# A change to a kernel

A Trainium2 kernel in Tile. Each change is traced through the code before it is run; then its result is given, and at the end why.

## The inputs

From the reference program:

~~~python
D_MODEL = 1024
BATCH = 1
SEQ = 256
DEPTH = 1
D_MIX = D_MODEL
NSA_HEADS = 8
NSA_KV_GROUPS = 2
NSA_HEAD_DIM = 64
NSA_HPG = NSA_HEADS // NSA_KV_GROUPS
CMP_BLOCK = 32
CMP_STRIDE = 16
CMP_HIDDEN = 256
SLC_BLOCK = 64
SLC_TOPK = 8
WINDOW = 512
FORCE_SCORE = 1e4
GLA_HEADS = 4
GLA_DK = 64
GLA_DV = 128
GLA_GATE_RANK = 16
GLA_TAU = 16.0
GLA_CHUNK = 64
ROPE_THETA = 500000.0
ROT_DIM = NSA_HEAD_DIM // 4
D_FF = 2816
CONV_W = 3
EPS = 1e-6
Q_BLOCK = 64
NEG = -1e30
NSA_Q_W = NSA_HEADS * NSA_HEAD_DIM
NSA_KV_W = NSA_KV_GROUPS * NSA_HEAD_DIM
GLA_QK_W = GLA_HEADS * GLA_DK
GLA_V_W = GLA_HEADS * GLA_DV
IN_SPLITS = [NSA_Q_W, 6 * NSA_KV_W, 3 * NSA_HEADS, GLA_QK_W, GLA_QK_W, GLA_V_W, GLA_GATE_RANK, GLA_V_W]
D_IN = sum(IN_SPLITS)
GRID_W = 64
D_CONV = 1024
CONV_WIDTH = 3
N_HEADS = 8
N_KV_HEADS = 2
HEAD_DIM = 128
AXIS_DIM = HEAD_DIM // 2
ROPE_THETA_2 = 10000.0
Q_BLOCK_2 = 128
D_Q = N_HEADS * HEAD_DIM
D_KV = N_KV_HEADS * HEAD_DIM
N_GROUPS = 8
EXPERTS_PER_GROUP = 8
def setup_inputs(seed=0):
    out = dict(first_inputs(seed))
    for name, value in second_inputs(seed + 1).items():
        if name != "x":
            out[name + "_2"] = value
    return out
def setup_inputs(seed=0):
    import zlib
    import numpy as np
    out = dict(_drawn_inputs(seed))
    spreads = {}
    factors = {'nsa_q_norm': 3.837,
     'nsa_k_norm': 4.188,
     'cmp_pos_k': 5.382,
     'norm1_g_2': 2.675,
     'q_norm_g_2': 8.0,
     'k_norm_g_2': 8.0,
     'norm2_g_2': 3.097}
    for name, (base, spread) in spreads.items():
        noise = np.random.default_rng([zlib.crc32(name.encode()), seed]).standard_normal(out[name].shape)
        drawn = base * np.exp(spread * noise) if base else spread * noise
        out[name] = __import__('jax').numpy.asarray(drawn.astype(out[name].dtype))
    for name, factor in factors.items():
        out[name] = (out[name] * factor).astype(out[name].dtype)
    return out
~~~

## The kernel

This version passes the check below. Parts that the changes do not touch are left out, as marked.

~~~python
from contextlib import ExitStack
import numpy as np
import concourse.bass as bass
import concourse.tile as tile
from concourse import mybir
from concourse._compat import with_exitstack
F32 = mybir.dt.float32
F32R = mybir.dt.float32r
BF = mybir.dt.bfloat16
I32 = mybir.dt.int32
AF = mybir.ActivationFunctionType
OP = mybir.AluOpType
AX = mybir.AxisListType
S, D = 256, 1024
EPS = 1e-6
NEG = -1e30
DFF = 2816
NE, DE = 64, 512
SLOTS = 32
RSQRT_MAGIC = float(0x5F3759DF)
def _consts():
    f = np.float32
# ... lines 23 to 33 left out
    def rope(t):
        a = (t.astype(f)[..., None] * inv).astype(f)
        cs, sn = np.cos(a).astype(f), np.sin(a).astype(f)
        return np.concatenate([cs, cs], -1), np.concatenate([-sn, sn], -1)
# ... lines 38 to 55 left out
CST, CLAY = _consts()
# ... lines 57 to 61 left out
PCOLS = _o
# ... lines 63 to 66 left out
RCOLS = _o
def _pack(inp):
    col = lambda a: np.asarray(a).reshape(-1, 128).T
    pe = lambda a: np.asarray(a)[0].reshape(16, 2, 64).transpose(1, 2, 0).reshape(128, 16)
    cw = np.asarray(inp["conv_w"])[0].reshape(3, 44, 128).transpose(2, 1, 0).reshape(128, 132)
    cw2 = np.asarray(inp["conv_w_2"])[0].reshape(3, 8, 128).transpose(2, 1, 0).reshape(128, 24)
    par = np.concatenate([col(inp["attn_norm"]), col(inp["ffn_norm"]), col(inp["norm1_g_2"]), col(inp["norm2_g_2"]),
                          cw, col(inp["conv_b"]), cw2, pe(inp["cmp_pos_k"]), pe(inp["cmp_pos_v"])], 1)
    r = lambda a: np.asarray(a).reshape(-1)
    row = np.concatenate([r(inp["nsa_q_norm"]), r(inp["nsa_k_norm"]), r(inp["gla_out_norm"]), r(inp["q_norm_g_2"]),
                          r(inp["k_norm_g_2"]), r(inp["norm2_g_2"])])[None]
    wg2 = np.concatenate([np.asarray(inp["gla_w_gate2"])[0], np.asarray(inp["gla_b_gate"])], 0)
    return np.ascontiguousarray(par), np.ascontiguousarray(row), np.ascontiguousarray(wg2)
@with_exitstack
def block_kernel(ctx: ExitStack, tc: tile.TileContext, A, out, dbg=None, stop=None):
    nc = tc.nc
    dbg = dbg or {}
    consts = ctx.enter_context(tc.tile_pool(name="consts", bufs=1))
    res = ctx.enter_context(tc.tile_pool(name="res", bufs=1))
    NR = 4
    ring = ctx.enter_context(tc.tile_pool(name="ring", bufs=NR))
    def dump(name, t):
        if name in dbg:
            nc.sync.dma_start(dbg[name], t)
    def load_raw(w, c0, n, name, k0=0, nk=8):
        t = ring.tile([128, nk, n], F32, name=name, tag="w")
        nc.sync.dma_start(t, w[k0 * 128:(k0 + nk) * 128, c0:c0 + n].rearrange("(k p) n -> p k n", p=128))
        return t
    dense = ExitStack()
    hla = dense.enter_context(tc.tile_pool(name="hla", bufs=4))
    xpool = dense.enter_context(tc.tile_pool(name="xpool", bufs=1))
    hlp = [[(hla, 4)], 0]
    def split(src, name, pool=None):
        sh = list(src.shape)
        if pool is None:
# ... lines 102 to 107 left out
            hi = pool.tile(sh, F32R, name=name + "h", tag="hi")
            lo = pool.tile(sh, F32R, name=name + "l", tag="lo")
        else:
            hi = pool.tile(sh, F32R, name=name + "h")
            lo = pool.tile(sh, F32R, name=name + "l")
        nc.scalar.activation(hi, src, AF.Copy)
        nc.vector.tensor_sub(lo, src, hi.bitcast(F32))
        return hi, lo
    def load_k(w, c0, n, name, k0=0, nk=8):
        out_, per = [], 1024 // n
        for k in range(k0, k0 + nk, 2 * per):
            raw = load_raw(w, c0, n, name, k, 2 * per)
            out_ += [(k + j * per, split(raw[:, j * per:(j + 1) * per], name)) for j in range(2)]
        return out_
    def load_c(w, c0, n, name):
        out_ = []
        for c in range(c0, c0 + n, 256):
            raw = load_raw(w, c, 256, name)
            out_ += [split(raw[:, :, j * 128:(j + 1) * 128], name) for j in range(2)]
        return out_
    xres = res.tile([128, 2, D], F32, name="xres")
    h1 = res.tile([128, 2, D], F32, name="h1")
    ident = consts.tile([128, 128], F32, name="ident")
    nc.scalar.dma_start(ident, A["ident"])
    par = consts.tile([128, PCOLS], F32, name="par")
# ... lines 133 to 135 left out
    cst = consts.tile([128, CST.shape[1]], F32, name="cst")
    def cc(k):
        o, n = CLAY[k]
        return cst[:, o:o + n]
    def pp(k):
        o, n = PLAY[k]
        return par[:, o:o + n]
    def rr(k):
        o, n = RLAY[k]
        return row[:, o:o + n]
    identb = consts.tile([128, 128], BF, name="identb")
    negb = consts.tile([128, 128], BF, name="negb")
    cmpb = consts.tile([128, 2, 16], BF, name="cmpb")
    beforeb = consts.tile([128, 128], BF, name="beforeb")
    onesb = consts.tile([128, 128], BF, name="onesb")
    def rsqrt_mean(ss, n, width, name):
        p = ss.shape[0]
        v = small.tile([p, n], F32, name=name + "v")
        nc.vector.tensor_scalar(v, ss, 1.0 / width, EPS, op0=OP.mult, op1=OP.add)
        y = small.tile([p, n], F32, name=name + "y")
        t = small.tile([p, n], F32, name=name + "t")
# ... lines 157 to 162 left out
        return y
    def copy(i, o, a, scale=None):
        if i % 2:
            nc.scalar.activation(o, a, AF.Copy, scale=1.0 if scale is None else scale)
        elif scale is None:
            nc.vector.tensor_copy(o, a)
        else:
            nc.vector.tensor_scalar(o, a, scale, None, op0=OP.mult)
    def gained_T(src, gain, pt_of, xp=None, half=None):
        hi, lo = xp or (xpool.tile([128, 8, S], F32R, name="xh"), xpool.tile([128, 8, S], F32R, name="xl"))
        for k2 in range(4) if half is None else (2 * half, 2 * half + 1):
            pt = pt_of()
            for k in range(2):
# ... lines 176 to 178 left out
            for k in range(2):
                kt = 2 * k2 + k
                p = pt[:, k * 256:k * 256 + 256]
                nc.scalar.activation(hi[:, kt], p, AF.Copy, scale=gain[:, kt:kt + 1])
                nc.vector.scalar_tensor_tensor(lo[:, kt], p, gain[:, kt:kt + 1], hi[:, kt].bitcast(F32),
                                               op0=OP.mult, op1=OP.subtract)
        return hi, lo
    def rstd_of(src, junk, name):
        sh = small.tile([128, 2, 2], F32, name=name + "sh")
        ss = small.tile([128, 2], F32, name=name + "ss")
        for h in range(2):
            for t in range(2):
                s = slice(h * 512, (h + 1) * 512)
                nc.scalar.activation(junk[:, s], src[:, t, s], AF.Square, accum_out=sh[:, h, t:t + 1])
        nc.vector.tensor_add(ss, sh[:, 0], sh[:, 1])
        return rsqrt_mean(ss, 2, D, name)
    def row_of(col, pool, pt_of, name):
        p = pt_of()
        for t in range(2):
            nc.tensor.matmul(p[:, t * 128:(t + 1) * 128], col[:, t:t + 1].to_broadcast([128, 128]), ident, start=True, stop=True)
        r = pool.tile([128, S], F32, name=name)
        nc.vector.tensor_copy(r, p[:, :S])
        return r
    def tokmm(o, xp, t, pieces, first=True, last=True):
        for j, (k0, wp) in enumerate(pieces):
            nk = wp[0].shape[1]
            n = 0
            for a, b in ((0, 0), (1, 0), (0, 1)):
                for k in range(nk):
                    nc.tensor.matmul(o, xp[a][:, k0 + k, t * 128:(t + 1) * 128], wp[b][:, k], start=(first and j == 0 and n == 0),
                                     stop=(last and j == len(pieces) - 1 and n == 3 * nk - 1))
                    n += 1
    def featmm(o, wp, xp, nk=8):
        n = 0
        for a, b in ((0, 0), (1, 0), (0, 1)):
            for k in range(nk):
                nc.tensor.matmul(o, wp[b][:, k], xp[a][:, k], start=(n == 0), stop=(n == 3 * nk - 1))
                n += 1
    TILE = dict(reuse_waits="tile")
    HL1 = 2
    w_in = A["w_in"]
    m1 = ExitStack()
    late = m1.enter_context(tc.tile_pool(name="late", bufs=1))
    small = m1.enter_context(tc.tile_pool(name="small1", bufs=2))
    mix = m1.enter_context(tc.tile_pool(name="mix", bufs=1))
    hlb = m1.enter_context(tc.tile_pool(name="hl1", bufs=HL1))
    hlp[0] = [(hla, 4), (hlb, HL1)]
    psum = m1.enter_context(tc.tile_pool(name="psum1", bufs=1, space=bass.MemoryType.PSUM))
    def pf(name="pf"):
        return psum.tile([128, 512], F32, name=name, tag="f", bufs=3)
    def pc_(name="pc"):
        return psum.tile([128, 512], F32, name=name, tag="c", bufs=2)
    def pt_(name="pt"):
        return psum.tile([128, 512], F32, name=name, tag="t", bufs=2)
    def po_(name="po"):
        return psum.tile([128, 512], F32, name=name, tag="o", bufs=1)
    xp = gained_T(xres, pp("attn_norm"), pf)
    cT = mix.tile([128, 2, S], F32, name="cT", tag="eT", bufs=2)
    pcv = pf()
    for i in range(2):
        raw = ring.tile([128, 8, 128], F32, name="w_cmp", tag="w")
        nc.sync.dma_start(raw, w_in[:, 512 + 128 * i:640 + 128 * i].rearrange("(k p) n -> p k n", p=128))
        featmm(pcv[:, i * 256:(i + 1) * 256], split(raw, "w_cmp"), xp)
    rstd = rstd_of(xres, h1[:, 1], "n1")
    row = mix.tile([128, 640], F32, name="row")
    nc.scalar.dma_start(row, A["row"][:, :640].to_broadcast([128, 640]))
    w_gg = mix.tile([128, 8, 48], F32, name="w_gg")
    nc.gpsimd.memset(w_gg, 0.0)
    nc.scalar.dma_start(w_gg[:, :, 0:24], w_in[:, 1280:1304].rearrange("(k p) n -> p k n", p=128))
    nc.scalar.dma_start(w_gg[:, :, 32:48], w_in[:, 2328:2344].rearrange("(k p) n -> p k n", p=128))
    wg2 = mix.tile([17, 256], F32, name="wg2")
    nc.scalar.dma_start(wg2, A["wg2"])
    w2c = mix.tile([128, 2, 2, 64], F32, name="w2c")
    nc.scalar.dma_start(w2c[:, 0], A["cmp_w2_k"].rearrange("(k p) n -> p k n", p=128))
    nc.scalar.dma_start(w2c[:, 1], A["cmp_w2_v"].rearrange("(k p) n -> p k n", p=128))
    qg = late.tile([128, 2, 8, 64], F32, name="qg", tag="qg_og")
    qsq = h1[:, 0].rearrange("p (t h d) -> p t h d", t=2, h=8)
    kg = mix.tile([128, 2, 4, 64], F32, name="kg", tag="kg_kdk")
    ksqq = mix.tile([128, 2, 4, 64], F32, name="ksqq", tag="ksqq_la")
    vv = mix.tile([128, 2, 4, 64], F32, name="vv")
    gt = mix.tile([128, 2, 8, 3], F32, name="gt")
    pqs = [pf(), pf()]
    wq = load_k(w_in, 0, 512, "w_q")
    nc.sync.dma_start(cst, A["cst"])
    nc.gpsimd.tensor_copy(identb, ident)
    nc.gpsimd.tensor_copy(negb, cc("negm"))
    nc.gpsimd.tensor_copy(cmpb, cc("cmpm").rearrange("p (t n) -> p t n", t=2))
    nc.gpsimd.tensor_copy(beforeb, cc("before"))
    nc.gpsimd.memset(onesb, 1.0)
    for pc in wq:
        for t in range(2):
            tokmm(pqs[t], xp, t, [pc], first=(pc[0] == 0), last=(pc[0] == 6))
    rrow = row_of(rstd, mix, pc_, "rrow1")
    rr2 = rrow[:, None, :].to_broadcast([128, 2, S])
    nc.vector.tensor_mul(cT, pcv.rearrange("p (i t) -> p i t", i=2), rr2)
    for t in range(2):
        pq = pqs[t]
        pq8 = pq.rearrange("p (h d) -> p h d", h=8)
        nc.scalar.activation(qsq[:, t], pq8, AF.Square, scale=rstd[:, t:t + 1])
        nc.vector.scalar_tensor_tensor(qg[:, t], pq8, rstd[:, t:t + 1], rr("qg")[:, None, :].to_broadcast([128, 8, 64]),
                                       op0=OP.mult, op1=OP.mult)
    pks = [pf(), pf()]
    for pc in load_k(w_in, 768, 512, "w_kv"):
        for t in range(2):
            tokmm(pks[t], xp, t, [pc], first=(pc[0] == 0), last=(pc[0] == 6))
    ggp = split(w_gg, "w_gg", pool=mix)
    for t in range(2):
        pk = pks[t]
        pk4 = pk.rearrange("p (b c g d) -> p b c g d", b=2, c=2, g=2)
        nc.scalar.activation(ksqq[:, t].rearrange("p (b g) d -> p b g d", b=2), pk4[:, :, 0], AF.Square, scale=rstd[:, t:t + 1])
        for b in range(2):
            nc.vector.scalar_tensor_tensor(kg[:, t, 2 * b:2 * b + 2], pk4[:, b, 0], rstd[:, t:t + 1],
                                           rr("kg")[:, 64 + 64 * b:128 + 64 * b][:, None, :].to_broadcast([128, 2, 64]),
                                           op0=OP.mult, op1=OP.mult)
        nc.scalar.activation(vv[:, t].rearrange("p (b g) d -> p b g d", b=2), pk4[:, :, 1], AF.Copy, scale=rstd[:, t:t + 1])
    pg = pc_()
    featmm(pg[:48, :S], ggp, xp)
    gl = mix.tile([17, S], F32, name="gl")
    nc.gpsimd.memset(gl, 1.0)
    nc.vector.tensor_mul(gl[:16], pg[32:48, :S], rrow[32:48])
    gr = mix.tile([128, S], F32, name="gr", tag="gr_pcT")
# ... lines 300 to 303 left out
        nc.tensor.transpose(pt[:, t * 128:(t + 1) * 128], gr[:, t * 128:(t + 1) * 128], ident)
    nc.scalar.activation(gt.rearrange("p t h c -> p t (h c)"), pt[:, :256].rearrange("p (t c) -> p t c", t=2)[:, :, :24],
                         AF.Tanh, scale=0.5)
    nc.vector.tensor_scalar(gt, gt, 0.5, 0.5, op0=OP.mult, op1=OP.add)
    nc.vector.tensor_mul(gt[:, :, :, 0], gt[:, :, :, 0], cc("cmpok")[:, :, None].to_broadcast([128, 2, 8]))
    qt = mix.tile([128, 2, S], F32, name="qt")
    kt_ = mix.tile([128, 2, S], F32, name="kt_")
    for i, dst in enumerate((qt, kt_)):
        pq = pf()
        for f, wp in enumerate(load_c(w_in, 1304 + 256 * i, 256, "w_gqk")):
            featmm(pq[:, f * 256:(f + 1) * 256], wp, xp)
        copy(i, dst.rearrange("p f t -> p (f t)"), pq)
    def rope1(x, nh, name):
        a = small.tile([128, 2, nh, 16], F32, name=name + "a", bufs=1)
        b = small.tile([128, 2, nh, 16], F32, name=name + "b", bufs=1)
        co = cc("ropec").rearrange("p (t d) -> p t d", t=2)
        si = cc("ropes").rearrange("p (t d) -> p t d", t=2)
        nc.vector.tensor_mul(a, x[:, :, :, 0:16], co[:, :, None, :].to_broadcast([128, 2, nh, 16]))
        nc.vector.tensor_mul(b[:, :, :, 0:8], x[:, :, :, 8:16], si[:, :, None, 0:8].to_broadcast([128, 2, nh, 8]))
        nc.vector.tensor_mul(b[:, :, :, 8:16], x[:, :, :, 0:8], si[:, :, None, 8:16].to_broadcast([128, 2, nh, 8]))
        nc.vector.tensor_add(x[:, :, :, 0:16], a, b)
    qss = small.tile([128, 16], F32, name="qss")
    nc.vector.tensor_reduce(qss, qsq.rearrange("p t h d -> p (t h) d"), axis=AX.X, op=OP.add)
    qrs = rsqrt_mean(qss, 16, 64, "qr")
    kss = small.tile([128, 8], F32, name="kss2")
    nc.vector.tensor_reduce(kss, ksqq.rearrange("p t h d -> p (t h) d"), axis=AX.X, op=OP.add)
    krs = rsqrt_mean(kss, 8, 64, "kr")
    qg3 = qg.rearrange("p t h d -> p (t h) d")
    nc.vector.tensor_mul(qg3, qg3, qrs[:, :, None].to_broadcast([128, 16, 64]))
    kg3 = kg.rearrange("p t h d -> p (t h) d")
    nc.vector.tensor_mul(kg3, kg3, krs[:, :, None].to_broadcast([128, 8, 64]))
    rope1(qg, 8, "rq")
    rope1(kg, 4, "rk")
    kd = h1[:, 1].rearrange("p (t h u d) -> p t h u d", t=2, h=4, u=2)
    for t in range(2):
        nc.scalar.activation(kd[:, t], kg[:, t][:, :, None, :].to_broadcast([128, 4, 2, 64]), AF.Copy)
    qT = mix.tile([128, 4, S], F32, name="qT")
    kT = mix.tile([128, 4, S], F32, name="kT")
    for t in range(2):
        pt = pt_()
        for p in range(4):
            nc.tensor.transpose(pt[:, p * 128:(p + 1) * 128], qg[:, t, 2 * p:2 * p + 2].rearrange("p a d -> p (a d)"), ident)
        nc.scalar.activation(qT[:, :, t * 128:(t + 1) * 128], pt.rearrange("p (a t) -> p a t", a=4), AF.Copy, scale=0.125)
        pt = pt_()
        for p in range(4):
            nc.tensor.transpose(pt[:, p * 128:(p + 1) * 128], kd[:, t, p].rearrange("p a d -> p (a d)"), ident)
        nc.vector.tensor_copy(kT[:, :, t * 128:(t + 1) * 128], pt.rearrange("p (a t) -> p a t", a=4))
    dump("qT", qT)
    dump("kT", kT)
    sel = mix.tile([128, 2, 2, 64], F32, name="sel")
# ... lines 354 to 357 left out
    tb = mix.tile([128, 2, 16, 2, 16], F32, name="tb", tag="tb_amq")
    nc.gpsimd.memset(tb, 0.0)
    for i, pe in enumerate((pp("pe_k"), pp("pe_v"))):
# ... lines 361 to 363 left out
        cd = late.tile([128, 2, 16, 16], F32, name="cd", tag="cd", bufs=2)
        nc.scalar.activation(cd.rearrange("p g a b -> p (g a b)"), pd, AF.Copy)
        for g in range(2):
            for h in range(2):
# ... lines 368 to 381 left out
    hid = mix.tile([128, 128], F32, name="hid")
# ... lines 383 to 385 left out
    hidT = mix.tile([128, 2, 2, 2, 16], F32, name="hidT")
    nc.vector.tensor_copy(hidT.rearrange("p a b c d -> p (a b c d)"), pt[:, :128])
    hv = mix.tile([128, 2, 2, 4, 16], F32, name="hv")
# ... lines 389 to 396 left out
    vc = mix.tile([128, 8, 64], F32, name="vc")
    vr = small.tile([128, 64], F32, name="vr", bufs=1)
    nc.scalar.activation(vr, pv[:, 0:64], AF.Copy)
    nc.gpsimd.tensor_mul(vc, vr[:, None, :].to_broadcast([128, 8, 64]),
                         cc("hmask")[:, :, None].to_broadcast([128, 8, 64]))
    kc = small.tile([32, 64], F32, name="kc", bufs=1)
    ksq = small.tile([32, 64], F32, name="ksq", bufs=1)
    kss = small.tile([32, 1], F32, name="kss")
# ... lines 405 to 407 left out
    ra = small.tile([32, 16], F32, name="kra")
    rb = small.tile([32, 2, 8], F32, name="krb")
# ... lines 410 to 413 left out
    kcd = small.tile([128, 2, 64], F32, name="kcd", bufs=1)
# ... lines 415 to 418 left out
    kcT = mix.tile([128, 2, 2, 16], F32, name="kcT")
    kct = small.tile([128, 2, 16], F32, name="kct")
# ... lines 421 to 423 left out
    mixh = late.tile([128, 8, S], F32R, name="mixh")
    mixl = late.tile([128, 8, S], F32R, name="mixl")
    def put_mix(k0, n, cols, p):
        nc.scalar.activation(mixh[:, k0:k0 + n, cols], p, AF.Copy)
        nc.vector.tensor_sub(mixl[:, k0:k0 + n, cols], p, mixh[:, k0:k0 + n, cols].bitcast(F32))
    la = mix.tile([128, 2, 256], F32, name="la", tag="ksqq_la")
    py = pf()
    for t in range(2):
        nc.tensor.matmul(py[:, t * 256:(t + 1) * 256], gl[:, t * 128:(t + 1) * 128], wg2, start=True, stop=True)
    e = mix.tile([128, 512], F32, name="gle", tag="eT", bufs=2)
    nc.scalar.activation(e, py, AF.Abs)
    nc.scalar.activation(e, e, AF.Exp, scale=-1.0)
    nc.scalar.activation(e, e, AF.Ln, bias=1.0)
    nc.vector.scalar_tensor_tensor(la.rearrange("p t f -> p (t f)"), py, 0.0, e, op0=OP.min, op1=OP.subtract)
    bT = mix.tile([128, 2, S], F32, name="bT")
    pb_ = pf()
    for f in range(2):
        for t in range(2):
            nc.tensor.matmul(pb_[:, f * 256 + t * 128:f * 256 + (t + 1) * 128], la[:, t, f * 128:(f + 1) * 128], cc("tri"),
                             start=True, stop=True)
    nc.vector.tensor_copy(bT.rearrange("p f t -> p (f t)"), pb_)
    b4 = bT.rearrange("p f (c i) -> p (f c) i", i=64)
    def decays(name, kind):
        e = mix.tile([128, 2, S], F32, name=name, tag="eT", bufs=2)
        src, sc_ = bT, (1.0 if kind == 0 else -1.0) / 16
        if kind == 2:
            nc.gpsimd.tensor_sub(e.rearrange("p f (c i) -> p (f c) i", i=64), b4, b4[:, :, 63:64].to_broadcast([128, 8, 64]))
            src = e
        nc.scalar.activation(e, src, AF.Exp, scale=sc_)
        nc.gpsimd.tensor_mul(e, e, rr2)
        return e
    dec = mix.tile([128, 8], F32, name="dec")
    nc.scalar.activation(dec[:, :, None], b4[:, :, 63:64], AF.Exp, scale=1.0 / 16)
    nc.vector.scalar_tensor_tensor(qt, qt, 0.125, decays("e0", 0), op0=OP.mult, op1=OP.mult)
    kdT = late.tile([128, 2, S], F32, name="kdT", tag="cd", bufs=2)
    nc.vector.tensor_mul(kdT, kt_, decays("e2", 2))
    nc.vector.tensor_mul(kt_, kt_, decays("e1", 1))
    pcT = mix.tile([128, S], F32, name="pcT", tag="gr_pcT")
    ptc = pt_("ptc")
    for t in range(2):
# ... lines 464 to 470 left out
        mx = small.tile([128, 8], F32, name="cmx")
        nc.vector.tensor_reduce(mx, sc3, axis=AX.X, op=OP.max)
        pc = mix.tile([128, 8, 16], F32, name="pc", bufs=2)
        nc.vector.tensor_sub(pc, sc3, mx[:, :, None].to_broadcast([128, 8, 16]))
        nc.scalar.activation(pc, pc, AF.Exp)
        sm = small.tile([128, 8], F32, name="csm")
        nc.vector.tensor_reduce(sm, pc, axis=AX.X, op=OP.add)
        nc.vector.reciprocal(sm, sm)
        nc.vector.tensor_mul(sm, sm, gt[:, t, :, 0])
        nc.vector.tensor_mul(pc, pc, sm[:, :, None].to_broadcast([128, 8, 16]))
        nc.tensor.transpose(ptc[:, t * 128:(t + 1) * 128], pc.rearrange("p h n -> p (h n)"), ident)
    nc.scalar.activation(pcT, ptc[:, :256], AF.Copy)
    kdk = mix.tile([128, 2, 256], F32, name="kdk", tag="kg_kdk")
    pt = pf()
    for t in range(2):
        for f in range(2):
            nc.tensor.transpose(pt[:, t * 256 + f * 128:t * 256 + (f + 1) * 128], kdT[:, f, t * 128:(t + 1) * 128], ident)
    nc.scalar.activation(kdk.rearrange("p t f -> p (t f)"), pt, AF.Copy)
    gv = h1[:, 0].rearrange("p (t v) -> p t v", t=2)
    go = h1[:, 1].rearrange("p (t v) -> p t v", t=2)
    for c0, dst in ((1816, gv), (2344, go)):
        pqs = [pf(), pf()]
        for pc in load_k(w_in, c0, 512, "w_gvo"):
            for t in range(2):
                tokmm(pqs[t], xp, t, [pc], first=(pc[0] == 0), last=(pc[0] == 6))
        for t in range(2):
            pq = pqs[t]
            nc.scalar.activation(dst[:, t], pq, AF.Copy if dst is gv else AF.Silu, scale=rstd[:, t:t + 1])
    st = [None]
    for c in range(3):
        t, hf = divmod(c, 2)
        hs = slice(hf * 64, hf * 64 + 64)
        pd = pf()
        for f in range(2):
            nc.tensor.matmul(pd[:, f * 256:(f + 1) * 256], kdk[hs, t, f * 128:(f + 1) * 128], gv[hs, t, f * 256:(f + 1) * 256],
                             start=True, stop=True)
        s_new = mix.tile([128, 2, 128], F32, name=f"st{c}")
        for f in range(2):
            for a in range(2):
                r = slice(a * 64, a * 64 + 64)
                src = pd[r, f * 256 + a * 128:f * 256 + (a + 1) * 128]
                if c == 0:
                    nc.vector.tensor_copy(s_new[r, f], src)
                else:
                    nc.vector.scalar_tensor_tensor(s_new[r, f], st[c][r, f], dec[r, f * 4 + c:f * 4 + c + 1], src,
                                                   op0=OP.mult, op1=OP.add)
        st.append(s_new)
    og = late.tile([128, 2, 4, 128], F32, name="og", tag="qg_og")
    for t in range(2):
        amq = mix.tile([128, 2, 2, 2, 128], F32, name="amq", tag="tb_amq")
        am, osq = amq[:, 0], amq[:, 1]
        for a in range(2):
            r = slice(a * 64, a * 64 + 64)
            pa = pf()
            for f in range(2):
                nc.tensor.matmul(pa[:, f * 128:(f + 1) * 128], kt_[r, f, t * 128:(t + 1) * 128],
# ... lines 527 to 529 left out
        for a in range(2):
            r = slice(a * 64, a * 64 + 64)
            pa = pf()
            for f in range(2):
                h = 2 * f + a
                o = pa[:, f * 128:(f + 1) * 128]
                nc.tensor.matmul(o, am[:, a, f], gv[:, t, h * 128:(h + 1) * 128], start=True, stop=False, skip_group_check=True)
                for hf in range(2):
                    c = 2 * t + hf
# ... lines 539 to 544 left out
        oss = small.tile([128, 4], F32, name="oss")
        nc.vector.tensor_reduce(oss, osq.rearrange("p f a d -> p (f a) d"), axis=AX.X, op=OP.add)
        ors = rsqrt_mean(oss, 4, 128, "or")
        nc.gpsimd.tensor_mul(go[:, t].rearrange("p (h d) -> p h d", h=4), go[:, t].rearrange("p (h d) -> p h d", h=4),
                             rr("gla_out")[:, None, :].to_broadcast([128, 4, 128]))
        for h in range(4):
            nc.vector.scalar_tensor_tensor(og[:, t, h], og[:, t, h], ors[:, h:h + 1], go[:, t, h * 128:(h + 1) * 128],
                                           op0=OP.mult, op1=OP.mult)
        pt = pf()
        for h in range(4):
            nc.tensor.transpose(pt[:, h * 128:(h + 1) * 128], og[:, t, h], ident)
        put_mix(4, 4, slice(t * 128, (t + 1) * 128), pt.rearrange("p (h t) -> p h t", h=4))
    for p in range(4):
        po = po_()
        for t in range(2):
# ... lines 560 to 572 left out
            for a in range(2):
                h = 2 * p + a
                sc = scs[a]
                mx = small.tile([128, 2], F32, name="smx", bufs=4)
                nc.vector.tensor_reduce(mx, sc.rearrange("p (b k) -> p b k", b=2)[:, :, :nk], axis=AX.X, op=OP.max, negate=True)
                pb = mix.tile([128, 2, 256], F32, name="pb", bufs=2)
                sm = small.tile([128, 2], F32, name="ssm", bufs=4)
# ... lines 580 to 591 left out
                pT = mix.tile([128, 4, 128], F32, name="pT", bufs=2)
                copy(a, pT[:, :nb].rearrange("p a b -> p (a b)"), pt[:, :nb * 128])
                pts.append(pT)
            for i in range(-1, nb):
                for a in range(2):
                    h = 2 * p + a
                    o = po[a * 64:(a + 1) * 64, t * 128:(t + 1) * 128]
                    if i < 0:
                        nc.tensor.matmul(o, vc[:, h], pcT[:, t * 128:(t + 1) * 128], start=True, stop=False,
                                         skip_group_check=True, tile_position=(0, a * 64))
                    else:
                        b, k = divmod(i, t + 1)
                        nc.tensor.matmul(o, vv[:, k, 2 * b + g], pts[a][:, i], start=False, stop=(i == nb - 1),
# ... lines 605 to 607 left out
    dump("mixT", mixh.bitcast(F32))
    accs = [[pf("acc"), pf("acc")], [pf("acc"), pc_("acc")]]
    def add_h1(n):
        for q in range(2):
            for t in range(2):
                c = slice(n * 512 + q * 256, n * 512 + (q + 1) * 256)
                nc.vector.tensor_add(h1[:, t, c], accs[n][t][:, q * 256:(q + 1) * 256], xres[:, t, c])
    for k0 in (4, 0):
        for n in range(2):
            for pc in load_k(A["w_out"], n * 512, 512, "w_out", k0=k0, nk=4):
                for t in range(2):
                    tokmm(accs[n][t], (mixh, mixl), t, [pc], first=(pc[0] == 4), last=(pc[0] == 2))
            if k0 == 0:
                add_h1(n)
    hp = None
    for half in range(2):
        hp = gained_T(h1, pp("ffn_norm"), pt_, hp, half)
    m1.close()
    dump("h1", h1)
    if stop == "mix":
        return dense.close()
    m2 = ExitStack()
    hlb = m2.enter_context(tc.tile_pool(name="hl2", bufs=6, **TILE))
    hlp[0] = [(hlb, 6), (hla, 4)]
    hlp[1] = 0
    small = m2.enter_context(tc.tile_pool(name="small2", bufs=2, **TILE))
    ff = m2.enter_context(tc.tile_pool(name="ff", bufs=1, **TILE))
    wk = m2.enter_context(tc.tile_pool(name="wkf", bufs=4, **TILE))
    psum = m2.enter_context(tc.tile_pool(name="psum2", bufs=1, space=bass.MemoryType.PSUM, **TILE))
    def pf(name="pf"):
        return psum.tile([128, 512], F32, name=name, tag="f", bufs=4)
    cw = pp("conv_w").rearrange("p (c j) -> p c j", j=3)
    cb = pp("conv_b")
    acc = [psum.tile([128, 512], F32, name=f"acc{i}") for i in range(4)]
    NCH = DFF // 128
    LAG = 2
    raws, rawd, gps = {}, {}, {}
    def up_split(ch):
        if ch % 2 == 0:
            raws[ch // 2] = [load_raw(A["w_up"], u * DFF + ch * 128, 256, f"w_up{u}") for u in range(2)]
        c = ch % 2
        return [split(raws[ch // 2][u][:, :, c * 128:(c + 1) * 128], f"w_up{u}") for u in range(2)]
    def down(ch):
        if ch % 2 == 0:
            rawd[0] = load_raw(A["w_down"], 0, D, "w_down", k0=ch, nk=2)
        wd = split(rawd[0][:, ch % 2:ch % 2 + 1], "w_down")
        gp = gps.pop(ch)
        for h in range(2):
            for t in range(2):
                for i, (a, b_) in enumerate(((0, 0), (1, 0), (0, 1))):
                    nc.tensor.matmul(acc[2 * t + h], gp[a][:, t * 128:(t + 1) * 128], wd[b_][:, 0, h * 512:(h + 1) * 512],
                                     start=(ch == 0 and i == 0), stop=(ch == NCH - 1 and i == 2))
    def up_mm(ch, cur):
        pu = pf()
        for kh in range(2):
            for u in range(2):
                for i, (a, b_) in enumerate(((0, 0), (1, 0), (0, 1))):
                    for k in range(4 * kh, 4 * kh + 4):
                        nc.tensor.matmul(pu[:, u * 256:(u + 1) * 256], cur[u][b_][:, k], hp[a][:, k],
                                         start=(kh == 0 and u == 0 and i == 0 and k == 0), stop=(i == 2 and k == 7),
                                         skip_group_check=True)
        return pu
    pus = [up_mm(ch, up_split(ch)) for ch in range(2)]
    rstd = rstd_of(h1, ff.tile([128, D], F32, name="junk2"), "n2")
    rrow = row_of(rstd, ff, pf, "rrow2")
    rr2 = rrow[:, None, :].to_broadcast([128, 2, S])
    nxt = up_split(2)
    for ch in range(NCH):
        if ch < 2:
            pu = pus[ch]
        else:
            cur, nxt = nxt, (up_split(ch + 1) if ch + 1 < NCH else None)
            pu = up_mm(ch, cur)
        v = wk.tile([128, 2, S], F32, name="v")
        nc.vector.tensor_mul(v, pu.rearrange("p (u t) -> p u t", u=2), rr2)
        us = []
        for u in range(2):
            k = u * NCH + ch
            uc = wk.tile([128, S], F32, name=f"uc{u}")
            nc.scalar.activation(uc, v[:, u], AF.Identity, scale=cw[:, k, 2:3], bias=cb[:, k:k + 1])
            nc.vector.scalar_tensor_tensor(uc[:, 1:], v[:, u, :255], cw[:, k, 1:2], uc[:, 1:], op0=OP.mult, op1=OP.add)
            nc.vector.scalar_tensor_tensor(uc[:, 2:], v[:, u, :254], cw[:, k, 0:1], uc[:, 2:], op0=OP.mult, op1=OP.add)
            us.append(uc)
        nc.scalar.activation(us[0], us[0], AF.Silu)
        g = wk.tile([128, S], F32, name="g")
        nc.gpsimd.tensor_mul(g, us[0], us[1])
        gh = wk.tile([128, S], F32R, name="gh")
        gl_ = wk.tile([128, S], F32R, name="gl")
        nc.scalar.activation(gh, g, AF.Copy)
        nc.gpsimd.tensor_sub(gl_, g, gh.bitcast(F32))
        gps[ch] = (gh, gl_)
# ... lines 699 to 703 left out
    for q in range(4):
        for t in range(2):
            s = slice(q * 256, (q + 1) * 256)
            nc.vector.tensor_add(h2[:, t, s], acc[2 * t + q // 2][:, q % 2 * 256:(q % 2 + 1) * 256], h1[:, t, s])
    m2.close()
    dump("h2", h2)
# ... lines 710 to 712 left out
    small = m3.enter_context(tc.tile_pool(name="small3", bufs=2, **TILE))
    mx3 = m3.enter_context(tc.tile_pool(name="m3", bufs=1, **TILE))
    wk = m3.enter_context(tc.tile_pool(name="wk3", bufs=2, **TILE))
    hlb = m3.enter_context(tc.tile_pool(name="hl3", bufs=2, **TILE))
    hlp[0] = [(hlb, 2), (hla, 4)]
    hlp[1] = 0
    psum = m3.enter_context(tc.tile_pool(name="psum3", bufs=1, space=bass.MemoryType.PSUM, **TILE))
    def pf(name="pf"):
        return psum.tile([128, 512], F32, name=name, tag="f", bufs=4)
    def pc_(name="pc"):
        return psum.tile([128, 512], F32, name=name, tag="c", bufs=2)
    def pt_(name="pt"):
        return psum.tile([128, 512], F32, name=name, tag="t", bufs=2)
    w_in2 = A["w_in_2"]
    row2 = wk.tile([128, 2, 128], F32, name="row2", bufs=1)
    nc.scalar.dma_start(row2.rearrange("p a d -> p (a d)"), A["row"][:, 384:640].to_broadcast([128, 256]))
    up = gained_T(h2, pp("norm1"), pf)
    q2 = mx3.tile([128, 2, 8, 128], F32, name="q2", tag="q2_ml")
    k2 = wk.tile([128, 2, 2, 128], F32, name="k2", bufs=1)
    q2s = h1.rearrange("p t (h d) -> p t h d", h=8)
    k2s = wk.tile([128, 2, 2, 128], F32, name="k2s", bufs=1)
    v2 = wk.tile([128, 2, 2, 128], F32, name="v2", bufs=1)
    for j in (2, 0, 1):
        pos = [pf(), pf()]
        for pc in load_k(w_in2, 3072 + 512 * j, 512, "w_qkv"):
            for t in range(2):
                tokmm(pos[t], up, t, [pc], first=(pc[0] == 0), last=(pc[0] == 6))
        if j == 2:
            rstd = rstd_of(h2, wk.tile([128, D], BF, name="junk3", bufs=1), "n3")
        for t in range(2):
            po = pos[t]
            nh = 4 if j < 2 else 2
            p3 = po[:, :nh * 128].rearrange("p (h d) -> p h d", h=nh)
            dst, dsq, h0, g_ = (q2, q2s, 4 * j, 0) if j < 2 else (k2, k2s, 0, 1)
            nc.scalar.activation(dsq[:, t, h0:h0 + nh], p3, AF.Square, scale=rstd[:, t:t + 1])
            nc.vector.scalar_tensor_tensor(dst[:, t, h0:h0 + nh], p3, rstd[:, t:t + 1],
                                           row2[:, g_][:, None, :].to_broadcast([128, nh, 128]), op0=OP.mult, op1=OP.mult)
            if j == 2:
                nc.scalar.activation(v2[:, t].rearrange("p h d -> p (h d)"), po[:, 256:512], AF.Copy, scale=rstd[:, t:t + 1])
    rrow = row_of(rstd, mx3, pf, "rrow3")
    rrow2 = mx3.tile([128, S], F32, name="rrow3sq")
    nc.vector.tensor_mul(rrow2, rrow, rrow)
# ... lines 755 to 757 left out
    qT2 = mx3.tile([128, 8, S], F32, name="qT2", tag="q2_mh")
    kT2 = wk.tile([128, 2, S], F32, name="kT2", bufs=1)
    for x, xs, nh, xT, nm in ((k2, k2s, 2, kT2, "rk2"), (q2, q2s, 8, qT2, "rq2")):
        ss = small.tile([128, 2 * nh], F32, name=nm + "ss")
        nc.vector.tensor_reduce(ss, xs.rearrange("p t h d -> p (t h) d"), axis=AX.X, op=OP.add)
        rs = rsqrt_mean(ss, 2 * nh, 128, nm)
        for t in range(2):
# ... lines 765 to 772 left out
            for h0 in range(0, nh, 4):
# ... lines 774 to 777 left out
                copy(t, xT[:, h0:h0 + n, t * 128:(t + 1) * 128], pt[:, :n * 128].rearrange("p (a t) -> p a t", a=n),
                     scale=None if nh == 2 else 128.0 ** -0.5)
    oh_ = mx3.tile([128, 8, S], F32R, name="oh_")
    ol_ = mx3.tile([128, 8, S], F32R, name="ol_")
    for h in range(8):
        g = h // 4
        sc = pc_()
        pb = wk.tile([128, 2, 256], F32, name="pb2", bufs=2)
        mx = small.tile([128, 2], F32, name="mx2", bufs=4)
        sm = small.tile([128, 2], F32, name="sm2", bufs=4)
# ... lines 788 to 799 left out
        pT = wk.tile([128, 2, 256], F32, name="pT2", bufs=2)
        copy(h, pT.rearrange("p a b -> p (a b)"), pt)
        po = pc_()
        for k in range(2):
            nc.tensor.matmul(po[:, :256], v2[:, k, g], pT[:, k], start=(k == 0), stop=(k == 1))
        nc.scalar.activation(oh_[:, h], po[:, :256], AF.Copy)
        nc.vector.tensor_sub(ol_[:, h], po[:, :256], oh_[:, h].bitcast(F32))
    op_ = (oh_, ol_)
    czh = mx3.tile([128, 8, S], F32R, name="czh")
    czl = mx3.tile([128, 8, S], F32R, name="czl")
    cw2 = pp("conv_w2").rearrange("p (c j) -> p c j", j=3)
    for b in range(4):
        p1s = [pf(), pf()]
        p2 = pf()
        for i, c0 in enumerate((1024, 2048)):
            for c, wp in enumerate(load_c(w_in2, c0 + 256 * b, 256, "w_ccx")):
                featmm(p1s[c][:, i * 256:(i + 1) * 256], wp, up)
        for c, wp in enumerate(load_c(w_in2, 256 * b, 256, "w_cb")):
            featmm(p2[:, c * 256:(c + 1) * 256], wp, up)
        for c in range(2):
            ch = 2 * b + c
            p1 = p1s[c]
            u = wk.tile([128, S], F32, name="cu")
            z = wk.tile([128, S], F32, name="cz")
            nc.vector.tensor_mul(u, p1[:, :256], rrow2)
            nc.vector.tensor_mul(u, p1[:, 256:], u)
            nc.scalar.activation(z, u, AF.Copy, scale=cw2[:, ch, 1:2])
            nc.vector.scalar_tensor_tensor(z[:, 1:], u[:, :255], cw2[:, ch, 0:1], z[:, 1:], op0=OP.mult, op1=OP.add)
            nc.vector.scalar_tensor_tensor(z[:, :255], u[:, 1:], cw2[:, ch, 2:3], z[:, :255], op0=OP.mult, op1=OP.add)
            nc.gpsimd.tensor_mul(z, z, rrow)
            nc.vector.tensor_mul(z, p2[:, c * 256:(c + 1) * 256], z)
            nc.scalar.activation(czh[:, ch], z, AF.Copy)
            nc.gpsimd.tensor_sub(czl[:, ch], z, czh[:, ch].bitcast(F32))
    czp = (czh, czl)
    mh = mx3.tile([128, 8, S], F32R, name="mh", tag="q2_mh")
    ml = mx3.tile([128, 8, S], F32R, name="ml", tag="q2_ml")
    for b in range(4):
        p1s, p2s = [pf(), pf()], [pf(), pf()]
        for i, (w, c0, xin, dst) in enumerate(((w_in2, 4608, up, p1s), (w_in2, 5632, up, p1s), (A["w_conv_out_2"], 0, czp, p2s),
                                               (A["w_attn_out_2"], 0, op_, p2s))):
            for c, wp in enumerate(load_c(w, c0 + 256 * b, 256, f"w_g{i}")):
                featmm(dst[c][:, (i % 2) * 256:(i % 2 + 1) * 256], wp, xin)
        for c in range(2):
            ch = 2 * b + c
            sg = wk.tile([128, 2, S], F32, name="sg")
            nc.vector.tensor_mul(sg, p1s[c].rearrange("p (u t) -> p u t", u=2), rr2)
            nc.scalar.activation(sg, sg, AF.Tanh, scale=0.5)
            nc.gpsimd.tensor_scalar(sg, sg, 0.5, 0.5, op0=OP.mult, op1=OP.add)
            nc.vector.tensor_mul(sg, p2s[c].rearrange("p (u t) -> p u t", u=2), sg)
            m = wk.tile([128, S], F32, name="m")
            nc.gpsimd.tensor_add(m, sg[:, 0], sg[:, 1])
            nc.scalar.activation(mh[:, ch], m, AF.Copy)
            nc.gpsimd.tensor_sub(ml[:, ch], m, mh[:, ch].bitcast(F32))
    h3 = h1
    for n in range(2):
        pos = [pf(), pf()]
        for pc in load_k(A["w_o_2"], n * 512, 512, "w_o"):
            for t in range(2):
                tokmm(pos[t], (mh, ml), t, [pc], first=(pc[0] == 0), last=(pc[0] == 6))
        for t in range(2):
            c = slice(n * 512, (n + 1) * 512)
# ... lines 861 to 867 left out
    ring2 = ctx.enter_context(tc.tile_pool(name="ring2", bufs=NR2, **TILE))
    small = ctx.enter_context(tc.tile_pool(name="small4", bufs=1, **TILE))
    mo = ctx.enter_context(tc.tile_pool(name="mo", bufs=1, **TILE))
    wk = ctx.enter_context(tc.tile_pool(name="wk4", bufs=2, **TILE))
    psum = ctx.enter_context(tc.tile_pool(name="psum4", bufs=1, space=bass.MemoryType.PSUM, **TILE))
    def ps(name="ps"):
        return psum.tile([128, 512], F32, name=name, tag="f", bufs=4)
    n_exp = [0]
    def load_exp(w, k0, nk, name):
        p, tag = (ring, "w") if n_exp[0] % (NR + NR2) < NR else (ring2, "w2")
        n_exp[0] += 1
        n = w.shape[1]
        t = p.tile([128, nk, n], F32, name=name, tag=tag)
        nc.sync.dma_start(t, w[k0 * 128:(k0 + nk) * 128].rearrange("(k p) n -> p k n", p=128))
        return t
    hf = xres
    wr = mo.tile([128, 8, 72], F32, name="wr")
    g2row = wk.tile([128, D], F32, name="g2row", tag="y")
# ... lines 886 to 888 left out
    fT = [wk.tile([128, 8, 128], F32, name="fT", tag="xg") for _ in range(2)]
    for k2 in range(4):
        for t in range(2):
# ... lines 892 to 894 left out
            for k in range(2):
                kt = 2 * k2 + k
                gain = pp("norm2")[:, kt:kt + 1]
                if k:
                    nc.scalar.activation(fT[t][:, kt], pt[:, 128:256], AF.Copy, scale=gain)
                else:
                    nc.vector.tensor_scalar(fT[t][:, kt], pt[:, :128], gain, None, op0=OP.mult)
    rstd = rstd_of(h3, hf[:, 1], "n4")
    lg = mo.tile([128, 2, 72], F32, name="lg")
    for t in range(2):
        po = ps()
        for k in range(8):
            nc.tensor.matmul(po[:, :72], fT[t][:, k], wr[:, k], start=(k == 0), stop=(k == 7))
        nc.vector.tensor_scalar(lg[:, t], po[:, :72], rstd[:, t:t + 1], None, op0=OP.mult)
    for t in range(2):
        nc.vector.scalar_tensor_tensor(hf[:, t], h3[:, t], rstd[:, t:t + 1], g2row, op0=OP.mult, op1=OP.mult)
    dump("lg", lg)
    iota = cc("iota")
# ... lines 913 to 915 left out
    gm = small.tile([128, 2], F32, name="gm")
    goh = small.tile([128, 2, 8], F32, name="goh")
    gix = small.tile([128, 2], F32, name="gix")
# ... lines 919 to 923 left out
    rm = small.tile([128, 2, 64], F32, name="rm")
    top = small.tile([128, 2, 8], F32, name="top")
    tix = small.tile([128, 2, 8], mybir.dt.uint32, name="tix")
    tif = small.tile([128, 2, 2], F32, name="tif")
# ... lines 928 to 935 left out
    E1 = mo.tile([128, 2, 64], F32, name="E1")
    E2 = mo.tile([128, 2, 64], F32, name="E2")
    Em = mo.tile([128, 2, 64], F32, name="Em")
    Eb = mo.tile([128, 2, 64], BF, name="Eb")
# ... lines 940 to 947 left out
    rk = mo.tile([128, 2, 64], F32, name="rk")
# ... lines 949 to 953 left out
    ge = small.tile([128, 2, 8], F32, name="ge")
    nc.vector.tensor_sub(ge, gl8, gm[:, :, None].to_broadcast([128, 2, 8]))
    nc.scalar.activation(ge, ge, AF.Exp)
    pgs = small.tile([128, 2], F32, name="pgs")
    nc.vector.tensor_reduce(pgs, ge, axis=AX.X, op=OP.add)
    we = small.tile([128, 2], F32, name="we")
    nc.vector.tensor_sub(we, top[:, :, 1], top[:, :, 0])
    nc.scalar.activation(we, we, AF.Exp)
    w1_ = small.tile([128, 2], F32, name="w1_")
    nc.vector.scalar_tensor_tensor(w1_, we, 1.0, pgs, op0=OP.add, op1=OP.mult)
    nc.vector.reciprocal(w1_, w1_)
    w2_ = small.tile([128, 2], F32, name="w2_")
    nc.vector.tensor_mul(w2_, we, w1_)
    Wm = mo.tile([128, 2, 64], F32, name="Wm")
# ... lines 968 to 970 left out
    most = mo.tile([128, 1], F32, name="most")
    nc.vector.tensor_reduce(most, pr[:, 128:192], axis=AX.X, op=OP.max)
    most_i = mo.tile([128, 1], I32, name="most_i")
# ... lines 974 to 977 left out
    oacc = [psum.tile([128, 512], F32, name=f"oacc{i}") for i in range(4)]
    for b4_ in range(NE // 4):
        oh = wk.tile([128, 2, 4, 32], F32, name="oh")
# ... lines 981 to 983 left out
        xg = wk.tile([128, 8, 128], F32, name="xg")
# ... lines 985 to 991 left out
        for i in range(4):
# ... lines 993 to 998 left out
            sw = wk.tile([128, 2, 4, 32], F32, name="sw")
# ... lines 1000 to 1005 left out
            swT = wk.tile([128, 2, 128], F32, name="swT")
            nc.scalar.activation(swT.rearrange("p t k -> p (t k)"), pt[:, :256], AF.Copy)
            ph = ps()
            for k in range(8):
# ... lines 1010 to 1014 left out
            a = wk.tile([128, 128], F32, name="a")
            nc.scalar.activation(a, ph[:, 0:128], AF.Silu)
            nc.vector.tensor_mul(a, ph[:, 128:256], a)
            pt = ps()
            nc.tensor.transpose(pt[:, :128], a, ident)
            aT = wk.tile([128, 128], F32, name="aT")
            nc.vector.tensor_copy(aT, pt[:, :128])
            y = wk.tile([128, D], F32, name="y")
# ... lines 1023 to 1037 left out
    with tc.If(most_r > SLOTS):
        ecur = mo.tile([128, 1], F32, name="ecur")
        nc.vector.memset(ecur, 0.0)
        with tc.For_i(0, NE) as e:
            wo = {}
            for src, nk, n in (("w1_2", 4, DE), ("w3_2", 4, DE), ("w2_2", 2, D)):
                wo[src] = [ring2.tile([128, nk, n], F32, name="wo", tag="w2") for _ in range(2)]
# ... lines 1045 to 1047 left out
            rke = wk.tile([128, 2], F32, name="rke")
            wme = wk.tile([128, 2], F32, name="wme")
            jk = wk.tile([128, 64], F32, name="jk")
            for t in range(2):
                for src, dst in ((rk, rke), (Wm, wme)):
                    nc.vector.scalar_tensor_tensor(jk, iota[:, 0:64], ecur, src[:, t], op0=OP.is_equal, op1=OP.mult,
                                                   accum_out=dst[:, t:t + 1])
            nc.vector.tensor_scalar(ecur, ecur, 1.0, None, op0=OP.add)
            for r in range(2):
                nc.vector.tensor_scalar(rke, rke, -float(SLOTS if r == 0 else 128), None, op0=OP.add)
                so = wk.tile([128, 2, 128], F32, name="so", tag="oh")
                sw = wk.tile([128, 2, 128], F32, name="swo", tag="sw")
# ... lines 1060 to 1062 left out
                xg = wk.tile([128, 8, 128], F32, name="xgo", tag="xg")
# ... lines 1064 to 1074 left out
                aa = wk.tile([128, 2, 512], F32, name="ao", tag="y")
# ... lines 1076 to 1086 left out
                swT = wk.tile([128, 2, 128], F32, name="swTo", tag="swT")
                nc.scalar.activation(swT.rearrange("p t k -> p (t k)"), pt[:, :256], AF.Copy)
                for h in range(2):
# ... lines 1090 to 1093 left out
                    y = wk.tile([128, 512], F32, name="yo", tag="y")
# ... lines 1095 to 1101 left out
_BIG = ["x", "w_in", "cmp_w1_k", "cmp_w2_k", "cmp_w1_v", "cmp_w2_v", "w_out", "w_up", "w_down", "w_in_2", "w_conv_out_2",
        "w_attn_out_2", "w_o_2", "w_group_2", "w_router_2", "w1_2", "w3_2", "w2_2"]
def arrays_of(inputs):
    par, row, wg2 = _pack(inputs)
    a = {"ident": np.eye(128, dtype=np.float32), "cst": CST, "par": par, "row": row, "wg2": wg2}
    for n in _BIG:
        v = np.ascontiguousarray(inputs[n])
        a[n] = v.reshape(v.shape[1:])
    return a
def kernel(**inputs):
    import concourse.bacc as bacc
    from concourse.bass_utils import run_bass_kernel_spmd
    arrays = arrays_of(inputs)
    nc = bacc.Bacc("TRN2", target_bir_lowering=False, num_devices=1)
    A = {n: nc.dram_tensor("in_" + n, a.shape, mybir.dt.from_np(a.dtype), kind="ExternalInput").ap() for n, a in arrays.items()}
    out = nc.dram_tensor("out_0_dram", (S, D), F32, kind="ExternalOutput").ap()
    with tile.TileContext(nc) as tc:
        block_kernel(tc, A, out)
    r = run_bass_kernel_spmd(nc, [{"in_" + n: a for n, a in arrays.items()}], core_ids=[0])
    return r.results[0]["out_0_dram"].reshape(1, S, D)
~~~

## The check

Each version is built for the chip and then run in the instruction-level simulator with its race detector on. The run must end, and the outputs must be finite and agree with the reference within bounds. A version can fail by a data race, a semaphore race, a deadlock, NaN or inf, wrong values, a read of memory that it has not written, or a refusal by the build. The simulator fills memory that was never written with NaN and refuses most reads of bytes that still belong to an earlier tile. Tile gives a tile its slot at its first write; tiles of one tag take their slots in the order in which the code first writes them, while other ready work may be reordered; a deadlock over slots is found when the kernel is built.

## Change 1, to the kernel above

~~~diff
--- before.py
+++ after.py
@@ -313,6 +313,16 @@
         for f, wp in enumerate(load_c(w_in, 1304 + 256 * i, 256, "w_gqk")):
             featmm(pq[:, f * 256:(f + 1) * 256], wp, xp)
         copy(i, dst.rearrange("p f t -> p (f t)"), pq)
+    gv = mix.tile([128, 2, 512], F32, name="gv")
+    go = h1[:, 1].rearrange("p (t v) -> p t v", t=2)
+    def gvo(c0, dst, func):
+        pqs = [pf(), pf()]
+        for pc in load_k(w_in, c0, 512, "w_gvo"):
+            for t in range(2):
+                tokmm(pqs[t], xp, t, [pc], first=(pc[0] == 0), last=(pc[0] == 6))
+        for t in range(2):
+            nc.scalar.activation(dst[:, t], pqs[t], func, scale=rstd[:, t:t + 1])
+    gvo(1816, gv, AF.Copy)
     def rope1(x, nh, name):
         a = small.tile([128, 2, nh, 16], F32, name=name + "a", bufs=1)
         b = small.tile([128, 2, nh, 16], F32, name=name + "b", bufs=1)
@@ -435,6 +445,7 @@
     nc.scalar.activation(e, e, AF.Exp, scale=-1.0)
     nc.scalar.activation(e, e, AF.Ln, bias=1.0)
     nc.vector.scalar_tensor_tensor(la.rearrange("p t f -> p (t f)"), py, 0.0, e, op0=OP.min, op1=OP.subtract)
+    gvo(2344, go, AF.Silu)
     bT = mix.tile([128, 2, S], F32, name="bT")
     pb_ = pf()
     for f in range(2):
@@ -486,16 +497,6 @@
         for f in range(2):
             nc.tensor.transpose(pt[:, t * 256 + f * 128:t * 256 + (f + 1) * 128], kdT[:, f, t * 128:(t + 1) * 128], ident)
     nc.scalar.activation(kdk.rearrange("p t f -> p (t f)"), pt, AF.Copy)
-    gv = h1[:, 0].rearrange("p (t v) -> p t v", t=2)
-    go = h1[:, 1].rearrange("p (t v) -> p t v", t=2)
-    for c0, dst in ((1816, gv), (2344, go)):
-        pqs = [pf(), pf()]
-        for pc in load_k(w_in, c0, 512, "w_gvo"):
-            for t in range(2):
-                tokmm(pqs[t], xp, t, [pc], first=(pc[0] == 0), last=(pc[0] == 6))
-        for t in range(2):
-            pq = pqs[t]
-            nc.scalar.activation(dst[:, t], pq, AF.Copy if dst is gv else AF.Silu, scale=rstd[:, t:t + 1])
     st = [None]
     for c in range(3):
         t, hf = divmod(c, 2)
~~~

### Trace

1. The diff, hunk by hunk.
 - Hunk 1 adds `gv = mix.tile([128, 2, 512], F32, name="gv")` as a new tag in `mix` (bufs=1). It also adds `go` as a view of `h1[:, 1]`, the helper `gvo` (PSUM tag "f", ring tag "w", the split tags), and the call `gvo(1816, gv, AF.Copy)` before `rope1`.
 - Hunk 2 adds `gvo(2344, go, AF.Silu)` after `la` is written.
 - Hunk 3 removes the old `gv` (a view of `h1[:, 0]`), the old `go` and the old loop.

2. Are the moved reads written in time? `gvo` reads `xp`, `rstd` and `w_in`, all made earlier. `rstd` holds the only "n1y" tile, and that tag has two slots. The later readers of `gv` (the `s_new` matmul and the `am` matmul) still follow both calls. That closes on the code order.

3. Does the early `gv` overwrite `qsq`, which is `h1[:, 0]` and is read afterwards by `tensor_reduce(qss, ...)`? The old alias would have done so. The new `gv` has its own bytes, so nothing is overwritten.

4. Does `go` overwrite `kd`, also in `h1[:, 1]`? `kd` is written after the first `gvo` and read by the transposes into `kT`. The second `gvo` comes later in code, and Tile tracks the write-after-read on `h1`. The junk written by `rstd_of(xres, h1[:, 1], "n1")` is older still.

5. PSUM tag "f" has three slots. In the first call, each trip of the loop before it ends with `copy(i, dst..., pq)`, so those slots release. `pqs` takes two and the two activations release them. In the second call `py` was last read by the `la` instruction, which precedes the call. At most three are wanted at once, and no holder waits for a later tile.

6. Ring and split tags: `load_k` with n=512 gives per=2 and k=0, 4. Each raw tile is 4*512*4 = 8192 bytes, with pieces for k = 0, 2, 4, 6. That is four hi/lo pairs against six slots in `hla` and `hlb`. The flags are `first` at 0 and `last` at 6, so each accumulation opens and ends once. The operands are legal: ScalarE reads PSUM, writes SBUF and takes a [128,1] scale.

7. Space: `gv` adds 2*512*4 = 4096 bytes per partition, while the vacated `h1[:, 0]` gives nothing back because `h1` stays in `res`. Is there room? Bytes per partition while `m1` is open:
 - consts: ident 512, par 264 columns (32+132+44+24+32) = 1056, five bf16 tiles 256*4+64 = 1088. The printed uses of `cst` need 128+32+128+32+32+2+128+8+64 = 554 columns = 2216. Sum 4872.
 - res 16384; ring 4*8192 = 32768; hla 4*2*4096 = 32768; xpool 16384; hl1 2*2*4096 = 16384.
 - late: qg_og 4096, cd 2*2048, mixh and mixl 16384. Sum 24576.
 These make 144136.

8. `mix` before the change, summed roughly in code order:
 - eT 4096, row 2560, w_gg 1536, wg2 1024, w2c 1024, kg 2048, ksqq 2048, vv 2048, gt 192: 16576.
 - the w_gg pair 3072, rrow1 1024, gl 1024, gr 1024, qt 2048, kt_ 2048, qT 4096, kT 4096: 35008.
 - sel 1024, tb 4096, hid 512, hidT 512, hv 1024, vc 2048, kcT 256, bT 2048, dec 32: 46560.
 - pc 1024, st0 to st2 3072, pb 4096, pT 4096: 58848.

9. `small1`: rope tiles 3072; vr, kc and ksq 768; kcd 512; kct 256; kra and krb 256; qss and kss2 192; the n1 tiles 96; qr and kr 576; kss 8; cmx and csm 128; smx and ssm 64; oss and or 128. Sum 6056, without padding.

10. Total before: 144136 + 58848 + 6056 = 209040. The Trainium skill's SBUF page gives 224 KiB active per partition less 16 KiB of descriptor scratch, about 208 KiB, or 212992 bytes. So at most 3952 bytes were free. After the change the total is 213136, which is 144 bytes over.

11. Could a left-out line lower the sum? Parts of `_consts` and `split` and the other gaps are unseen, but the sum counts only printed tiles and the columns of `cst` that printed lines use. Padding and unprinted columns (second-layer rope tables, say) would only add. Tag sharing is already counted, and `gv` carries no shared tag. The remaining doubt is the "about" in the limit.

12. Weighing: order, PSUM slots, aliases and flags close on their lines. The 4096 new bytes do not fit beside the pools open in the first part, and slot allocation meets that before any instruction runs. The forecast is a refusal by the build for lack of SBUF space. A pass remains possible if the allocator offers more than 208 KiB.

Verdict before the run: the build refuses it (chance of passing: 22 in 100).

### Result

The version was refused by the build.

~~~text
ValueError: Not enough space for pool "hl1" with 16 kb per partition, max_allocated=0 in MemoryType.SB. There was 12.59375 kb per partition left
  Pool allocated at kernel.py:224
  line 1120, in kernel: block_kernel(tc, A, out)
~~~

## Trying a fix

Step 10 found this lack of space: "hl1" needs 16 kb and 12.59375 remain, 3488 bytes short, against 4096 for `gv = mix.tile(...)`. A repair must return 3488 bytes; `h1[:, 0]` serves once `qss` is reduced before the early `gvo(1816, gv, AF.Copy)`.

~~~diff
--- before.py
+++ after.py
@@ -314,5 +314,5 @@
             featmm(pq[:, f * 256:(f + 1) * 256], wp, xp)
         copy(i, dst.rearrange("p f t -> p (f t)"), pq)
-    gv = mix.tile([128, 2, 512], F32, name="gv")
+    gv = h1[:, 0].rearrange("p (t v) -> p t v", t=2)
     go = h1[:, 1].rearrange("p (t v) -> p t v", t=2)
     def gvo(c0, dst, func):
@@ -323,4 +323,6 @@
         for t in range(2):
             nc.scalar.activation(dst[:, t], pqs[t], func, scale=rstd[:, t:t + 1])
+    qss = small.tile([128, 16], F32, name="qss")
+    nc.vector.tensor_reduce(qss, qsq.rearrange("p t h d -> p (t h) d"), axis=AX.X, op=OP.add)
     gvo(1816, gv, AF.Copy)
     def rope1(x, nh, name):
@@ -333,6 +335,4 @@
         nc.vector.tensor_mul(b[:, :, :, 8:16], x[:, :, :, 0:8], si[:, :, None, 8:16].to_broadcast([128, 2, nh, 8]))
         nc.vector.tensor_add(x[:, :, :, 0:16], a, b)
-    qss = small.tile([128, 16], F32, name="qss")
-    nc.vector.tensor_reduce(qss, qsq.rearrange("p t h d -> p (t h) d"), axis=AX.X, op=OP.add)
     qrs = rsqrt_mean(qss, 16, 64, "qr")
     kss = small.tile([128, 8], F32, name="kss2")
~~~

Without the `gv` tile the pools return to their earlier sizes, so "hl1" has 16.59375 kb for its 16. The `qss` reduction, the only printed reader of `qsq`, now precedes the writes of `gv`, and Tile makes those writes wait for it. The remaining risk is a left-out line that uses `h1[:, 0]`, or a PSUM slot order hidden by the refusal; both look unlikely. Chance of passing: 90 in 100.

The patched version passed the check.

The run confirms that the pools fit and that `gv` in `h1[:, 0]` gives right values once `qss` is reduced first; it was not run on a chip. The patch cures the fault and keeps both early `gvo` calls. It gives up the separate bytes of `gv`: its writes now wait for the `qss` reduction. The run prints no free space, so the forecast's 16.59375 kb stays an inference.

## Why change 1 failed

The rule comes from the message: each pool must fit in the SBUF left per partition, and the pool named need not be the one that grew. Before the change `gv` was a view of `h1[:, 0]`, which stays in `res` and cost `mix` nothing. Its write also came late in the code, after the reduction into `qss`, so sharing bytes with `qsq` was safe.

On a chip. The build refuses this version, so no program exists and nothing reaches a chip.

The trace in hindsight. Steps 7 to 10 decided it, and their sums hold as a floor: 144 bytes over by the printed tiles. The message implies 3488 over, so if the limit is 212992, which the message does not print, 3344 bytes lay outside the sum, likely unprinted columns of `cst` and padding, as step 11 allowed. The doubt about "about 208 KiB" did not rescue the version. Step 3 named the danger that the old alias would bring; the patched version brings the alias back and moves the `qss` reduction ahead of it. Step 4's order for `go` and `kd` could not be tested in the refused version, and the patched version keeps it and passes.

To carry over. When a change adds a tile under a new tag to a pool, for example in place of a view of an existing tile, add up the pools open together, in bytes per partition, at each point while that pool is open, since the pool named in the refusal may not be the one that grew. If the view is kept and its write moved earlier, check the last read of the bytes it shares.
